# A change to a kernel

A Trainium2 kernel in raw Bass. Each change is traced through the code before it is run; then its result is given, and at the end why.

## The inputs

From the reference program:

~~~python
D_MODEL = 1024
BATCH = 1
SEQ = 1024
DEPTH = 2
D_MIX = D_MODEL
A_WIDTH = D_MIX // 2
A_GROUPS = 8
A_GDIM = A_WIDTH // A_GROUPS
CHUNK = 128
B_HEADS = 8
HEAD_DIM = (D_MIX - A_WIDTH) // B_HEADS
B_WIDTH = B_HEADS * HEAD_DIM
IDX_HEADS = 8
IDX_DIM = HEAD_DIM
TOPK_MAX = 256
Q_BLOCK = 128
ROPE_THETA = 10000.0
LN_EPS = 1e-5
ALPHA = (2.0 * DEPTH) ** 0.25
BETA = (8.0 * DEPTH) ** -0.25
SPLITS = (A_WIDTH, A_WIDTH, A_WIDTH, B_WIDTH, HEAD_DIM, HEAD_DIM, B_WIDTH,
          IDX_HEADS * IDX_DIM, IDX_DIM, IDX_HEADS)
D_IN = sum(SPLITS)
SPLIT_POINTS = tuple(int(p) for p in np.cumsum(SPLITS)[:-1])
DEPTH_2 = 1
GRID_W = 64
PLE_DIM = 256
ATT_HEADS = 8
ATT_KV_HEADS = 2
HEAD_DIM_2 = 128
DN_HEADS = 8
DN_DK = 128
DN_DV = 128
CONV_K = 5
CHUNK_2 = 64
EPS = 1e-6
ATT_W = ATT_HEADS * HEAD_DIM_2
KV_W = ATT_KV_HEADS * HEAD_DIM_2
DN_KW = DN_HEADS * DN_DK
DN_VW = DN_HEADS * DN_DV
_drawn_inputs = setup_inputs
def setup_inputs(seed=0):
    out = dict(first_inputs(seed))
    for name, value in second_inputs(seed + 1).items():
        if name != "x":
            out[name + "_2"] = value
    return out
def setup_inputs(seed=0):
    import zlib
    import numpy as np
    out = dict(_drawn_inputs(seed))
    spreads = {}
    factors = {'v_norm_g': 8.0,
     'v_norm_b': 8.0,
     'b_spatial': 8.0,
     'norm_pre_2': 2.885,
     'q_norm_2': 8.0,
     'k_norm_2': 8.0,
     'dn_norm_2': 21.26,
     'norm_post_2': 13.985,
     'ple_norm_2': 18.176}
    for name, (base, spread) in spreads.items():
        noise = np.random.default_rng([zlib.crc32(name.encode()), seed]).standard_normal(out[name].shape)
        drawn = base * np.exp(spread * noise) if base else spread * noise
        out[name] = __import__('jax').numpy.asarray(drawn.astype(out[name].dtype))
    for name, factor in factors.items():
        out[name] = (out[name] * factor).astype(out[name].dtype)
    return out
~~~

## The kernel

This version passes the check below. Parts that the changes do not touch are left out, as marked.

~~~python
from contextlib import ExitStack
import numpy as np
import concourse.bass as bass
from concourse import mybir
F32 = mybir.dt.float32
F32R = mybir.dt.float32r
I32 = mybir.dt.int32
U32 = mybir.dt.uint32
ALU = mybir.AluOpType
ACT = mybir.ActivationFunctionType
AX = mybir.AxisListType.X
P = 128
SEQ = 1024
D = 1024
NT = SEQ // P
KC = D // P
HALF = 512
DEPTH = 2
# ... lines 19 to 24 left out
FREE_BLOCKS = TOP // P
# ... lines 26 to 81 left out
        self.ps = keep.enter_context(nc.psum_tensor("psum", [P, 8, HALF], F32))
# ... lines 83 to 119 left out
class Conditioning:
    def __init__(self, k, jobs, wa, homes):
# ... lines 122 to 124 left out
        self.s_zero, self.s_bias, self.s_acc, self.s_col, self.s_kept = (k.sem(n) for n in (
# ... lines 126 to 152 left out
    def sum_columns(self, pe, j, dst):
        pe.wait_ge(self.s_acc, KC * (j + 1))
        for b in range(self.jobs[j][2] // P):
            mm = pe.matmul(dst[:, b:b + 1], self.acc[j][:, b, :], self.k.cst[:, C_ONE:C_ONE + 1], start=True, stop=True)
        mm.then_inc(self.s_col, 1)
    def sum_rows(self, pe, j, banks):
# ... lines 159 to 162 left out
        mm.then_inc(self.s_col, 1)
class FirstTile:
    def __init__(self, k, ctx, l):
# ... lines 166 to 169 left out
        self.hf = k.sb(ctx, f"hf_first_{l}", [P, KC, P], side="right")
# ... lines 171 to 174 left out
        (self.s_x, self.s_w, self.s_st, self.s_mv, self.s_pow, self.s_rstd, self.s_xn, self.s_xT, self.s_hf) = (
# ... lines 176 to 184 left out
    def stats(self, dve):
        dve.wait_ge(self.s_x, 16)
        for i in range(2):
            dve.bn_stats(self.st[:, i, :], self.x[:, i * HALF:(i + 1) * HALF]).then_inc(self.s_st, 1)
        dve.wait_ge(self.s_st, 2)
        dve.bn_aggr(self.mv[:, :], self.st[:, :, :]).then_inc(self.s_mv, 1)
# ... lines 191 to 204 left out
    def modulate(self, act):
        k, l = self.k, self.l
        act.wait_ge(self.s_xT, 1)
        for kc in range(KC):
            ins = act.activation(self.hf[:, kc, :], k.ps[:, kc // 4, (kc % 4) * P:(kc % 4 + 1) * P], ACT.Identity,
                                 bias=k.modcol[:, l, kc:kc + 1], scale=k.modcol[:, l, KC + kc:KC + kc + 1])
        ins.then_inc(self.s_hf, 1)
class InputsAhead:
    def __init__(self, k, ctx):
# ... lines 214 to 221 left out
        (self.s_np, self.s_sx, self.s_pow, self.s_rx, self.s_xn, self.s_xT, self.s_hf, self.s_hi, self.s_lo, self.s_st,
# ... lines 223 to 227 left out
    def lend(self, stg):
        self.raw = [stg[i // 2][:, (i % 2) * HALF:(i % 2 + 1) * HALF] for i in range(4)]
        self.x = [stg[2], self.x1]
        self.hf = stg[3]
# ... lines 232 to 247 left out
    def square(self, act, n):
# ... lines 249 to 251 left out
        act.activation(self.hf[:, :], self.x[n][:, :], ACT.Square, accum_out=self.ss[:, n:n + 1]).then_inc(self.s_sx, 1)
# ... lines 253 to 265 left out
    def scale(self, act):
# ... lines 267 to 269 left out
        for kc in range(KC):
            ins = act.activation(self.hf[:, kc * P:(kc + 1) * P], self.k.ps[:, kc // 4, (kc % 4) * P:(kc % 4 + 1) * P],
                                 ACT.Copy, scale=self.npre[:, kc:kc + 1])
        ins.then_inc(self.s_hf, 1)
        act.wait_ge(self.s_hf, 1)
        act.activation(self.hs0[:, 0], self.hf[:, :].rearrange("p (c q) -> p c q", q=P), ACT.Copy).then_inc(self.s_hi, 1)
    def split(self, dve):
        dve.wait_ge(self.s_hi, 1)
        dve.tensor_tensor(self.hs0[:, 1], self.hf[:, :].rearrange("p (c q) -> p c q", q=P), self.hs0[:, 0].bitcast(F32),
                          ALU.subtract).then_inc(self.s_lo, 1)
    def store_h(self, sp):
        sp.wait_ge(self.s_hf, 1)
        sp.dma_start(self.k.t["hTd"][:, :, 0:P], self.hf[:, :].rearrange("p (c q) -> p c q", q=P)).then_inc(self.s_st, 16)
def stage_conditioning(k, first):
    nc, t, ps = k.nc, k.t, k.ps
    with ExitStack() as ctx:
        acc = k.sb(ctx, "mod_acc", [P, 2 * KC, P])
        wa = [k.sb(ctx, f"wa{i}", [P, 2 * D]) for i in range(4)]
        cd = Conditioning(k, ((0, 0, 2 * D),), [w[:, :] for w in wa], (acc[:, :, :],))
# ... lines 289 to 300 left out
        def _(sp):
            sp.dma_start(c_col[:, :], t["c"].rearrange("a (p k) -> p (a k)", p=P)).then_inc(s_c, 16)
            cd.load(sp, 0)
            cd.load_bias(sp)
            cd.load(sp, 1)
# ... lines 306 to 308 left out
            for kc in range(2, KC):
                cd.load(sp, kc)
# ... lines 311 to 313 left out
        def _(pool):
            cd.clear(pool)
            first.rstd(pool)
        @block.tensor
        def _(pe):
            pe.wait_ge(s_const, 32)
            cd.sum_columns(pe, 0, ps[:, 5, 0:2 * KC])
            first.turn(pe)
        @block.scalar
        def _(act):
            act.wait_ge(s_c, 16)
            act.activation(k.cond[:, :], c_col[:, :], ACT.Silu).then_inc(s_cond, 1)
            act.wait_ge(s_ang, 1)
            act.activation(k.ropecs[:, :, :, :], red[:, :, :, :], ACT.Sin).then_inc(s_sin, 1)
            act.wait_ge(cd.s_col, 1)
            act.activation(k.modcol[:, 0, 0:KC], ps[:, 5, 0:KC], ACT.Copy)
            act.activation(k.modcol[:, 0, KC:], ps[:, 5, KC:2 * KC], ACT.Copy, bias=1.0).then_inc(cd.s_kept, 1)
            act.wait_ge(cd.s_kept, 1)
            first.modulate(act)
        @block.vector
        def _(dve):
            link = chainer(dve, s_ch)
            dve.wait_ge(s_cond, 1)
            for kc in range(2):
                cd.accumulate(dve, kc)
            dve.wait_ge(s_const, 32)
            link(dve.tensor_copy(pos[:, :], pos_i[:, :]))
            for n in range(NT):
                ins = dve.tensor_scalar(ang[:, n, :], k.cst[:, C_IF:C_IF + HD // 2], pos[:, n:n + 1], None, ALU.mult)
            link(ins)
            link(dve.tensor_scalar(turns[:, 0], ang[:, :, :], 1.0 / (2.0 * np.pi), None, ALU.mult))
            link(dve.tensor_scalar(turns[:, 1], turns[:, 0], 0.25, None, ALU.add))
            link(dve.tensor_scalar(turns[:, :], turns[:, :], 12582912.0, None, ALU.add))
            link(dve.tensor_scalar(wholef[:, :], turns[:, :], -12582912.0, None, ALU.add))
            c1 = 6.28125
            c2 = float(np.float32(np.round((2 * np.pi - c1) * 2 ** 20) / 2 ** 20))
            c3 = float(np.float32(2 * np.pi - c1 - c2))
            for n, src in ((0, 0), (1, 1)):
                link(dve.scalar_tensor_tensor(red[:, n], wholef[:, n], -c1, ang[:, :, :], ALU.mult, ALU.add))
            link(dve.scalar_tensor_tensor(red[:, :], wholef[:, :], -c2, red[:, :], ALU.mult, ALU.add))
            link(dve.scalar_tensor_tensor(red[:, :], wholef[:, :], -c3, red[:, :], ALU.mult, ALU.add))
            link(dve.tensor_scalar(red[:, 1], red[:, 1], float(np.pi / 2), None, ALU.add))
            dve.tensor_scalar(red[:, :], red[:, :], 3.1415925, -3.1415925, ALU.min, ALU.max).then_inc(s_ang, 1)
            for kc in range(2, KC):
                cd.accumulate(dve, kc)
            first.stats(dve)
            first.normalise(dve)
            dve.wait_ge(s_sin, 1)
            dve.tensor_copy(k.rope[:, 0, :, 0, :], k.ropecs[:, 1])
            dve.tensor_copy(k.rope[:, 0, :, 1, :], k.ropecs[:, 1])
            dve.tensor_scalar(k.rope[:, 1, :, 0, :], k.ropecs[:, 0], -1.0, None, ALU.mult)
            dve.tensor_copy(k.rope[:, 1, :, 1, :], k.ropecs[:, 0]).then_inc(s_tab, 1)
def stage_index_inputs(k, l, x_in, h, first):
    nc, t, ps = k.nc, k.t, k.ps
    XB = 2
    with ExitStack() as ctx:
        xb = [first.x[:, :], h.score[:, 0:D]]
        xn = xb
        hf = [first.hf[:, :, :], h.score[:, D:2 * D].rearrange("p (c q) -> p c q", c=KC)]
        wa = [h.score[:, (2 + i) * D:(3 + i) * D] for i in range(2)]
        w_qi, w_sm = first.w_qi, first.w_sm
        st = k.sb(ctx, f"st_{l}", [P, 2, 2, 6])
        mv = k.sb(ctx, f"mv_{l}", [P, NT, 2])
        rstd = k.sb(ctx, f"rstd_{l}", [P, NT])
        power = k.sb(ctx, f"power_{l}", [P, 1])
        rq = k.sb(ctx, f"rq_{l}", [P, HEADS, 2, HD // 2])
        rk = k.sb(ctx, f"rk_{l}", [P, 2, 2, HD // 2])
        sq = [k.sb(ctx, f"sq{i}_{l}", [P, HEADS, 2, HD]) for i in range(2)]
        sk = [k.sb(ctx, f"sk{i}_{l}", [P, 2, 2, 2, HD]) for i in range(2)]
        cosq = k.sb(ctx, f"cosq_{l}", [P, HEADS, 2, HD // 2])
        sinq = k.sb(ctx, f"sinq_{l}", [P, HEADS, 2, HD // 2])
        cosk = k.sb(ctx, f"cosk_{l}", [P, 2, 2, HD // 2])
        sink = k.sb(ctx, f"sink_{l}", [P, 2, 2, HD // 2])
        s_x = [k.sem(f"x_loaded{i}") for i in range(XB)]
        s_mv, s_rstd, s_xn, s_xT, s_hT = (k.sem(n) for n in ("mean_var", "rstd", "xn", "xT", "hT"))
        s_mm, s_rope, s_rT, s_out, s_ch, s_pow = (k.sem(n) for n in
                                                  ("projected", "roped", "ropedT", "kept", "dve_chain", "pow_chain"))
        s_hf, s_hi, s_lo = k.sem("hT_float"), k.sem("hT_hi"), k.sem("hT_lo")
        jobs = ((l + 1, 0, D), (l + 1, 1, D), (l, 2, D)) if l + 1 < DEPTH else ((l, 2, D),)
        mod_sum = k.sb(ctx, f"mod_sum_{l}", [P, KC, P])
        gates = [k.gate[:, i, :].rearrange("p (b q) -> p b q", q=P) for i in range(DEPTH)]
        homes = (gates[l + 1], mod_sum[:, :, :], gates[l]) if l + 1 < DEPTH else (gates[l],)
        cd = Conditioning(k, jobs, wa, homes)
        per_tile = cd.pieces // NT
        sums_at = {4: 0, 7: 1} if l + 1 < DEPTH else {}
        block = ctx.enter_context(nc.Block())
        def qbank(n):
# ... lines 401 to 406 stand in the diff
                if n > XB:
                    sp.wait_ge(s_xT, n - XB)
                sp.dma_start(xb[n % XB], x_in[n * P:(n + 1) * P, :]).then_inc(s_x[n % XB], 16)
                if n == 2:
                    cd.load_bias(sp)
                if n >= 2:
                    for r in range(per_tile * (n - 2), per_tile * (n - 1)):
                        cd.load(sp, r)
            for r in range(per_tile * (NT - 2), cd.pieces):
                cd.load(sp, r)
        @block.gpsimd
        def _(pool):
            pool.memset(power[:, :], -0.5).then_inc(s_pow, 1)
            pool.wait_ge(s_pow, 1)
            cd.clear(pool)
            def split_hT(n):
                pool.wait_ge(s_hi, n + 1)
                tk = slice(n * P, (n + 1) * P)
                pool.tensor_tensor(h.hT[:, 1, :, tk], hf[n % 2], h.hT[:, 0, :, tk].bitcast(F32),
                                   ALU.subtract).then_inc(s_lo, 1)
            for n in range(1, NT):
                pool.wait_ge(s_mv, n)
                pool.tensor_scalar(rstd[:, n:n + 1], mv[:, n, 1:2], LN_EPS, None, ALU.add).then_inc(s_pow, 1)
                pool.wait_ge(s_pow, n + 1)
                pool.tensor_tensor(rstd[:, n:n + 1], rstd[:, n:n + 1], power[:, :], ALU.pow).then_inc(s_rstd, 1)
                split_hT(n - 1)
            split_hT(NT - 1)
        @block.tensor
        def _(pe):
            def turn_x(n):
# ... lines 437 to 444 stand in the diff
                mm.then_inc(s_xT, 1)
            def project(n):
# ... lines 447 to 453 stand in the diff
                    pe.wait_ge(s_rope, n - 1)
                for kc in range(KC):
                    pe.matmul(qbank(n), hf[n % 2][:, kc, :], w_qi[:, kc, :],
                              start=(kc == 0), stop=(kc == KC - 1))
                if n:
                    pe.wait_ge(s_rope, n)
                for kc in range(KC):
                    mm = pe.matmul(kbank(n), hf[n % 2][:, kc, :], w_sm[:, kc, :],
                                   start=(kc == 0), stop=(kc == KC - 1))
                mm.then_inc(s_mm, 1)
            def turn_roped(n):
                pe.wait_ge(s_rope, n + 1)
                if n:
                    pe.wait_ge(s_out, n)
                turn_tile(pe, k, 2, sq[n % 2][:, :, :, :].rearrange("p h x d -> p (h x d)"), HEADS)
# ... lines 469 to 481 stand in the diff
        def _(act):
            def modulate(n):
                act.wait_ge(s_xT, n)
                if n >= 2:
                    act.wait_ge(s_mm, n - 1)
                    act.wait_ge(s_lo, n - 1)
                for kc in range(KC):
                    ins = act.activation(hf[n % 2][:, kc, :],
# ... lines 490 to 495 stand in the diff
                act.activation(h.qs[:, :, tk], ps[:, 2:4, :].rearrange("p a (j q) -> p (a j) q", j=4), ACT.Copy)
# ... lines 497 to 510 stand in the diff
            act.activation(k.gate[:, l, :], ps[:, 0:2, :].rearrange("p a b -> p (a b)"), ACT.Copy).then_inc(cd.s_kept, 1)
            keep_turned(NT - 1)
        @block.vector
        def _(dve):
            link = chainer(dve, s_ch)
            def stats(n):
                dve.wait_ge(s_x[n % XB], 16 * ((n + 1) // XB))
                dve.bn_stats(st[:, n % 2, 0, :], xb[n % XB][:, 0:HALF])
                link(dve.bn_stats(st[:, n % 2, 1, :], xb[n % XB][:, HALF:D]))
                dve.bn_aggr(mv[:, n, :], st[:, n % 2, :, :]).then_inc(s_mv, 1)
            def normalise(n):
                dve.wait_ge(s_rstd, n)
                dve.tensor_scalar(xn[n % 2][:, :], xb[n % XB][:, :], mv[:, n, 0:1], rstd[:, n:n + 1],
                                  ALU.subtract, ALU.mult).then_inc(s_xn, 1)
            def rope(n):
                dve.wait_ge(s_mm, n + 1)
                if n >= 2:
                    dve.wait_ge(s_rT, n - 1)
                src = qbank(n).rearrange("p (h a d) -> p h a d", h=HEADS, a=2)
                sm = kbank(n)
                srk = sm[:, 0:3 * HD].rearrange("p (h a d) -> p h a d", h=3, a=2)[:, 0:3:2]
                cos, sin = k.rope[:, 0, n], k.rope[:, 1, n]
                dve.tensor_tensor(cosq[:, :, :, :], src, bc(cos, 1, HEADS), ALU.mult)
                dve.tensor_tensor(cosk[:, :, :, :], srk, bc(cos, 1, 2), ALU.mult)
                for a in range(2):
                    dve.tensor_tensor(sinq[:, :, a, :], src[:, :, 1 - a, :], bc(sin[:, a], 1, HEADS), ALU.mult)
                    ins = dve.tensor_tensor(sink[:, :, a, :], srk[:, :, 1 - a, :], bc(sin[:, a], 1, 2), ALU.mult)
                link(ins)
                dve.tensor_copy(h.val[:, n, 0, :], sm[:, HD:2 * HD])
                dve.tensor_copy(h.val[:, n, 1, :], sm[:, HD:2 * HD])
                dve.tensor_scalar(h.widx[:, n, :], sm[:, 3 * HD:], float(HEADS ** -0.5), None, ALU.mult)
                dve.tensor_tensor(rq[:, :, :, :], cosq[:, :, :, :], sinq[:, :, :, :], ALU.add)
                link(dve.tensor_tensor(rk[:, :, :, :], cosk[:, :, :, :], sink[:, :, :, :], ALU.add))
                q64 = rq[:, :, :, :].rearrange("p h a d -> p h (a d)")
                k64 = bc(rk[:, :, :, :].rearrange("p h a d -> p h (a d)"), 2, 2)
                dve.tensor_copy(sq[n % 2][:, :, 0, :].bitcast(F32R), q64)
                link(dve.tensor_copy(sk[n % 2][:, :, 0].bitcast(F32R), k64))
                dve.tensor_tensor(sq[n % 2][:, :, 1, :].bitcast(F32R), q64, sq[n % 2][:, :, 0, :], ALU.subtract)
                link(dve.tensor_tensor(sk[n % 2][:, :, 1].bitcast(F32R), k64, sk[n % 2][:, :, 0], ALU.subtract))
                dve.engine_nop().then_inc(s_rope, 1)
# ... lines 551 to 570 stand in the diff
            rope(NT - 1)
def stage_select(k, l, h, block):
    nc, t, ps = k.nc, k.t, k.ps
    BLOCKS = range(FREE_BLOCKS, NT)
    NB = len(BLOCKS)
    SCORED = NB * HEADS
    CHUNKS = (Q0, V0, ZA0, U0, ZB0)
    OWN = NB - 2
    WIDE = SC_OFF[NB] - SC_OFF[OWN]
    HI_BITS = [float(1 << (16 + i)) for i in range(14, -1, -1)]
    LO_BITS = [float(1 << i) for i in range(15, -1, -1)]
    ROUNDS_AT = {7: 1, 9: 1, 10: 2, 11: 2, 12: 2, 13: 2, 14: 2, 17: 1, 18: 2, 20: 2, 21: 2, 22: 2, 25: 1, 26: 2, 27: 2,
                 28: 2, 29: 2, 30: 1}
    FIRST_ROUND = {j: sum(v for i, v in ROUNDS_AT.items() if i < j) for j in ROUNDS_AT}
    with ExitStack() as ctx:
        ring = h.qs[:, :, :].rearrange("p r (x n) -> p r x n", x=2)
        RING, STAGING, LEAD, TMP = HEADS, 3, 2, 4
        PRE_RING, PRE, PRE_TILES, LAG = 4, KC, NT // 2, 5
        SLICES = len(CHUNKS) * KC
        pre = k.sb(ctx, f"prering_{l}", [P, PRE_RING, 2, HALF], F32R)
        stg = [k.sb(ctx, f"stg{i}_{l}", [P, HALF]) for i in range(STAGING)]
        tmp = [k.sb(ctx, f"ptmp{i}_{l}", [P, HALF]) for i in range(TMP)]
        rboth = k.sb(ctx, f"rbuf_{l}", [P, 2, SEQ])
        rbuf = [rboth[:, i, :] for i in range(2)]
        low = rboth[:, :, :].rearrange("p a b -> p (a b)")[:, 0:WIDE]
        key = k.sb(ctx, f"key_{l}", [P, WIDE])
        wide = [slice(SC_OFF[OWN + b] - SC_OFF[OWN], SC_OFF[OWN + b + 1] - SC_OFF[OWN]) for b in range(2)]
        sign = k.sb(ctx, f"sign_{l}", [P, WIDE], mybir.dt.bfloat16)
        junk = k.sb(ctx, f"junk_{l}", [P, SC_OFF[-1]], mybir.dt.uint8)
        cnt = k.sb(ctx, f"cnt_{l}", [P, NB])
        sgn = k.sb(ctx, f"sgn_{l}", [P, NB])
        need = k.sb(ctx, f"need_{l}", [P, NB])
        cur = k.sb(ctx, f"cur_{l}", [P, NB], U32)
        cand = k.sb(ctx, f"cand_{l}", [P, NB], U32)
        kept = k.sb(ctx, f"kept_{l}", [P, NB], U32)
        wcnt, wneed, wstep, wbias, wnext, whigh, wlow = (k.sb(ctx, f"{n}_{l}", [P, 2]) for n in (
            "wcnt", "wneed", "wstep", "wbias", "wnext", "whigh", "wlow"))
        s_log, s_relu, s_acc, s_ch = (k.sem(n) for n in ("logits", "relu", "accumulated", "dve_chain"))
        s_w = [k.sem(f"w_loaded{i}") for i in range(STAGING)]
        s_st = [k.sem(f"stored{i}") for i in range(TMP)]
        s_hi, s_lo, s_used, s_mm, s_ev, s_pre = (k.sem(n) for n in (
            "w_hi", "w_lo", "slice_used", "projected", "evacuated", "early_slice_used"))
        s_key, s_rest, s_found, s_pc = (k.sem(n) for n in ("keys_ready", "low_used", "wide_found", "pool_chain"))
        s_bias = [k.sem(f"wide_bias{b}") for b in range(2)]
        s_cnt = [k.sem(f"wide_counted{b}") for b in range(2)]
        def place(n):
            return (0, n) if n < PRE else divmod(n - PRE, KC)
        def wait_slice(eng, j):
            c, kc = divmod(j, KC)
            if kc < KC - 1:
                eng.wait_ge(s_used, c * (KC - 1) + kc + 1)
            else:
                eng.wait_ge(s_mm, NT * (c + 1))
        def bank(m):
            return ps[:, (m + PRE_TILES) % NT, :]
        @block.sync
        def _(sp):
            w = t["w_in"][l].rearrange("(k p) n -> p k n", p=P)
            for n in range(PRE + SLICES):
                c, kc = place(n)
                if n >= STAGING:
                    sp.wait_ge(s_lo, n - STAGING + 1)
                sp.dma_start(stg[n % STAGING][:, :], w[:, kc, CHUNKS[c]:CHUNKS[c] + HALF]).then_inc(s_w[n % STAGING], 16)
        @block.tensor
        def _(pe):
            def early(q):
                kc, r = divmod(q, 3 * PRE_TILES)
                m, x = divmod(r, 3)
                if r == 0:
                    pe.wait_ge(s_lo, kc + 1)
                w_hi, w_lo = pre[:, kc % PRE_RING, 0, :], pre[:, kc % PRE_RING, 1, :]
                tk = slice(m * P, (m + 1) * P)
                lhs, rhs = ((h.hT[:, 0, kc, tk], w_hi), (h.hT[:, 0, kc, tk], w_lo), (h.hT[:, 1, kc, tk], w_hi))[x]
                mm = pe.matmul(bank(m), lhs, rhs, start=(kc == 0 and x == 0), stop=(kc == KC - 1 and x == 2))
                if kc == KC - 1:
                    if x == 2:
                        mm.then_inc(s_mm, 1)
                elif r == 3 * PRE_TILES - 1:
                    mm.then_inc(s_pre, 1)
            n = 0
# ... lines 651 to 668 left out
            for j in range(SLICES):
# ... lines 670 to 672 left out
                for m in range(0 if c else PRE_TILES, NT):
                    if kc == 0 and c:
                        pe.wait_ge(s_ev, (c - 1) * NT + m + 1)
                    if CHUNKS[c] == ZB0:
                        f, half = divmod(m, 2)
                        fs, cols = slice(f * P, (f + 1) * P), slice(half * HALF, (half + 1) * HALF)
                        pairs = [(w_hi[:, fs], h.hT[:, 0, kc, cols]), (w_hi[:, fs], h.hT[:, 1, kc, cols]),
                                 (w_lo[:, fs], h.hT[:, 0, kc, cols])]
                    else:
                        tk = slice(m * P, (m + 1) * P)
                        pairs = [(h.hT[:, 0, kc, tk], w_hi), (h.hT[:, 0, kc, tk], w_lo), (h.hT[:, 1, kc, tk], w_hi)]
# ... lines 684 to 690 left out
        def _(act):
            def w_hi(n):
# ... lines 693 to 704 left out
                act.activation(dst, stg[n % STAGING][:, :], ACT.Copy).then_inc(s_hi, 1)
# ... lines 706 to 724 left out
            def count_wide(r):
                for b in range(2):
                    act.wait_ge(s_bias[b], r + 1)
                    act.activation(sign[:, wide[b]], key[:, wide[b]], ACT.Sign, bias=wbias[:, b:b + 1],
                                   accum_out=wcnt[:, b:b + 1]).then_inc(s_cnt[b], 1)
            n = 0
            for i in BLOCKS:
                keys = (i + 1) * P
                for hd in range(HEADS):
# ... lines 734 to 737 left out
                    act.activation(rbuf[n % 2][:, 0:keys], src[:, 0:keys], ACT.Relu,
                                   scale=float(HD ** -0.5)).then_inc(s_relu, 1)
# ... lines 740 to 754 left out
        def _(pool):
            link = chainer(pool, s_pc)
            def w_lo(n):
                pool.wait_ge(s_hi, n + 1)
# ... lines 759 to 811 left out
        def _(dve):
# ... lines 813 to 832 left out
            def count(op, scalars, blocks):
                for b in blocks:
                    s1 = scalars if isinstance(scalars, float) else scalars[:, b:b + 1]
# ... lines 836 to 838 left out
            def finish(blocks):
# ... lines 840 to 846 left out
                link(dve.tensor_scalar(need[:, cols], cnt[:, cols], -1.0, float(TOP), ALU.mult, ALU.add))
# ... lines 848 to 858 left out
            link(dve.tensor_scalar(cnt[:, :], cnt[:, :], float(TOP), None, ALU.is_ge))
            for b in range(NB):
                other = float(sizes[b] - TOP + 1)
                ins = dve.tensor_scalar(need[:, b:b + 1], cnt[:, b:b + 1], float(TOP) - other, other, ALU.mult, ALU.add)
# ... lines 863 to 867 left out
            for b in range(2):
                dve.tensor_scalar(wneed[:, b:b + 1], need[:, OWN + b:OWN + b + 1], 2.0, -float(sizes[OWN + b]),
# ... lines 870 to 893 left out
def stage_attend(k, l, h, block, done, following):
    nc, t, ps = k.nc, k.t, k.ps
# ... lines 896 to 899 left out
    scale = float(HD ** -0.5)
    VALUE_SLOTS = 3
    ROWS = GH // 2 * P
    with ExitStack() as ctx:
# ... lines 904 to 931 left out
        s_in, s_hi, s_lo, s_mv, s_rstd, s_vc, s_vg, s_vn, s_uz, s_wm, s_mix, s_pow = (k.sem(n) for n in (
# ... lines 933 to 1134 left out
        def _(act):
            def exps(n):
                keys = (TILE[n // HEADS] + 1) * P
                act.wait_ge(s_nm, n + 1)
                act.activation(pm[n % PM][:, 0:keys], pm[n % PM][:, 0:keys], ACT.Exp, bias=nm[:, n:n + 1], scale=scale,
# ... lines 1140 to 1178 left out
        def _(pool):
            def low(m):
                pool.wait_ge(s_hi, m + 1)
# ... lines 1182 to 1208 left out
        def _(dve):
# ... lines 1210 to 1218 left out
            def rope_sum(m):
# ... lines 1220 to 1223 left out
                dve.tensor_copy(sq[m % 2][:, :, 0, :].bitcast(F32R),
                                gq[m % 2][:, :].rearrange("p (h d) -> p h d", h=HEADS)).then_inc(s_hi, 1)
            def mask(n):
                i = TILE[n // HEADS]
                keys = (i + 1) * P
                bias = (free_bias[:, (FREE_BLOCKS - 1 - i) * P:] if i < FREE_BLOCKS
# ... lines 1230 to 1234 left out
                dve.tensor_tensor_reduce(pm[n % PM][:, 0:keys], src, bias, 1.0, NEG, ALU.add, ALU.max,
# ... lines 1236 to 1336 left out
def stage_first_output(k, l, x_in, x_out, first, ahead, block, begun):
    nc, t, ps = k.nc, k.t, k.ps
    with ExitStack() as ctx:
# ... lines 1340 to 1464 left out
        def _(act):
# ... lines 1466 to 1488 left out
            if first:
                first.modulate(act)
# ... lines 1491 to 1520 left out
        def _(dve):
# ... lines 1522 to 1526 left out
            for n in range(NT + 1):
                if first and n == 7:
                    first.stats(dve)
# ... lines 1530 to 1533 left out
                if n < NT:
# ... lines 1535 to 1542 left out
                    link(dve.scalar_tensor_tensor(z[:, :], xb[n % 2][:, :], float(ALPHA), z[:, :], ALU.mult, ALU.add))
# ... lines 1544 to 1557 left out
def stage_attention_inputs(k, a, ahead):
    nc, t, ps = k.nc, k.t, k.ps
# ... lines 1560 to 1566 left out
    with ExitStack() as ctx:
# ... lines 1568 to 1571 left out
        hf = [k.sb(ctx, f"fhf{i}", [P, KC, P]) for i in range(2)]
# ... lines 1573 to 1586 left out
        (s_in, s_sx, s_rx, s_xn, s_xT, s_hf, s_hi, s_lo, s_whi, s_wlo, s_mm, s_sq, s_v, s_sum, s_rh, s_cd, s_rp, s_rT,
         s_kept, s_ch, s_pow) = (k.sem(n) for n in (
# ... lines 1589 to 1602 left out
        def _(sp):
# ... lines 1604 to 1615 left out
            def store_h(n):
                sp.wait_ge(s_hf, n)
                sp.dma_start(t["hTd"][:, :, n * P:(n + 1) * P], hf[n % 2][:, :, :]).then_inc(s_st[n % 2], 16)
# ... lines 1619 to 1675 left out
        def _(pe):
            def turn_x(n):
                if n >= 2:
                    pe.wait_ge(s_xn, n - 1)
                    pe.wait_ge(s_hf, n - 1)
                turn_tile(pe, k, 0, xb[n % 2], KC).then_inc(s_xT, 1)
            def turn_roped(n):
                pe.wait_ge(s_rp, n + 1)
                if n:
                    pe.wait_ge(s_kept, n)
# ... lines 1686 to 1708 left out
        def _(act):
# ... lines 1710 to 1715 left out
            def scale_h(n):
# ... lines 1717 to 1720 left out
                for kc in range(KC):
                    ins = act.activation(hf[n % 2][:, kc, :], ps[:, kc // 4, (kc % 4) * P:(kc % 4 + 1) * P], ACT.Copy,
                                         scale=npre[:, kc:kc + 1])
                ins.then_inc(s_hf, 1)
# ... lines 1725 to 1737 left out
            def keep_turned(n):
# ... lines 1739 to 1743 left out
                act.activation(a.qT[:, :, n * P:(n + 1) * P],
                               ps[:, 5:8, :].rearrange("p a b -> p (a b)")[:, KVH * P:(KVH + QH) * P]
                               .rearrange("p (j q) -> p j q", j=QH), ACT.Copy).then_inc(s_kept, 1)
# ... lines 1747 to 1773 left out
        def _(dve):
# ... lines 1775 to 1778 left out
            def split_h(n):
                dve.wait_ge(s_hf, n)
                if n >= 2:
                    dve.wait_ge(s_mm, last(n - 2) + 1)
                dve.tensor_copy(hs[n % 2][:, 0], hf[n % 2][:, :, :]).then_inc(s_hi, 1)
                dve.wait_ge(s_hi, n)
                dve.tensor_tensor(hs[n % 2][:, 1], hf[n % 2][:, :, :], hs[n % 2][:, 0].bitcast(F32),
# ... lines 1786 to 1833 left out
def stage_dense_attention(k, a, branch):
    nc, t, ps = k.nc, k.t, k.ps
    N = NT * QH
    G = QH // KVH
    scale = float(D2 ** -0.5)
    THREE = ((0, 0), (0, 1), (1, 0))
    with ExitStack() as ctx:
# ... lines 1841 to 1929 left out
        def _(act):
# ... lines 1931 to 1934 left out
            def exps(n):
# ... lines 1936 to 1939 left out
                act.activation(pm[n % 3][:, :], src, ACT.Exp, bias=nm[:, n:n + 1], scale=scale,
# ... lines 1941 to 2057 left out
def stage_branch(k, yT, w_branch, gate_off, silu_off, mix_out, y_in=None, mix_in=None, ahead=None, conv=None, first=None):
    nc, t, ps = k.nc, k.t, k.ps
# ... lines 2060 to 2065 left out
    with ExitStack() as ctx:
# ... lines 2067 to 2079 left out
        s_hi, s_lo, s_hhi, s_hlo, s_yhi, s_ylo = (k.sem(n) for n in ("w_hi", "w_lo", "hT_hi", "hT_lo", "y_hi", "y_lo"))
# ... lines 2081 to 2162 left out
        def _(act):
# ... lines 2164 to 2176 left out
            for n in range(DONE, SLICES):
# ... lines 2178 to 2180 left out
                act.activation(ring[:, n % RING, 0, :], stg[n % STAGING][:, :], ACT.Copy).then_inc(s_hi, 1)
# ... lines 2182 to 2184 left out
            if ahead:
                for half in range(2):
                    n = SLICES + half
                    act.wait_ge(s_w[n % STAGING], loads(n, STAGING))
                    act.activation(ahead.w0[:, 0, half * HALF:(half + 1) * HALF], stg[n % STAGING][:, :],
                                   ACT.Copy).then_inc(s_hi, 1)
# ... lines 2191 to 2196 left out
        def _(pool):
            for n in range(DONE, SLICES):
# ... lines 2199 to 2207 left out
                pool.wait_ge(s_hi, n + 1 - DONE)
                pool.tensor_tensor(ring[:, n % RING, 1, :], stg[n % STAGING][:, :], ring[:, n % RING, 0, :].bitcast(F32),
                                   ALU.subtract).then_inc(s_lo, 1)
            if ahead:
                for half in range(2):
                    n = SLICES + half
                    at = slice(half * HALF, (half + 1) * HALF)
                    pool.wait_ge(s_hi, n + 1 - DONE)
# ... lines 2216 to 2307 left out
def make_decay(act, sc, cum, st, r):
# ... lines 2309 to 2311 left out
    for h in range(HG):
        ins = act.activation(sc.gap[r][:, h, :], sc.Rb[r][:, h, :], ACT.Relu, scale=-1.0, bias=cum[:, h:h + 1])
# ... lines 2314 to 2342 left out
def stage_conv(k, hg, hs, d, sc, ahead, block):
    nc, t, ps = k.nc, k.t, k.ps
# ... lines 2345 to 2351 left out
    with ExitStack() as ctx:
# ... lines 2353 to 2367 left out
        if decays:
# ... lines 2369 to 2379 left out
            s_jin, s_jhi, s_jlo, s_jmm, s_beta, s_z, s_e, s_g, s_cum, s_all, s_exp, s_ea = (k.sem(n) for n in (
                "decay_inputs", "decay_w_hi", "decay_w_lo", "decay_projected", "beta", "z", "exp", "g", "sums", "factors",
# ... lines 2382 to 2390 left out
        names = ("inputs", "tapsT", "taps", "pads", "projected", "raw", "convolved", "silu", "turned", "squares", "sums",
# ... lines 2392 to 2461 left out
        def _(pe):
# ... lines 2463 to 2475 left out
            def project(c):
                pe.wait_ge(s_wlo, c - BASE + 1)
                if ahead and c == BASE:
                    pe.wait_ge(s_copied, 1)
                for u in range(2 * c, 2 * c + 2):
                    pe.wait_ge(s_raw, u - 3)
                    for kc in range(KC):
                        part(u, kc)
# ... lines 2484 to 2580 left out
            for c in range(2, C):
                project(c)
# ... lines 2583 to 2602 left out
        def _(act):
# ... lines 2604 to 2665 left out
            def soft_decays():
# ... lines 2667 to 2674 left out
                act.activation(e, e, ACT.Ln, bias=1.0).then_inc(s_e, 1)
# ... lines 2676 to 2719 left out
        def _(pool):
# ... lines 2721 to 2761 left out
            pool.tensor_scalar(d.rq[:, :, :], d.rq[:, :, :], float(D2 ** -0.5), None, ALU.mult).then_inc(s_pc, 1)
# ... lines 2763 to 2875 left out
def stage_delta(k, hg, d, sc, block, last, following):
    nc, t, ps = k.nc, k.t, k.ps
    h0 = hg * HG
    B16 = P // BLK
    with ExitStack() as ctx:
# ... lines 2881 to 2950 left out
        def halves(r):
            lo, hi = slice(0, 64), slice(64, P)
            return (lo, hi) if r == 0 else (hi, lo)
# ... lines 2954 to 3024 left out
        def _(pe):
# ... lines 3026 to 3060 left out
            def last_left(st):
                for r in range(2):
                    pe.wait_ge(s_half, 2 * st + r + 1)
                for h in range(HG):
                    for r in range(2):
                        lo, hi = halves(r)
                        mm = pe.matmul(lbank(r)[hi, h, lo], NLT[st % 3][r][lo, h, hi], T[r][lo, h, lo], start=True, stop=True)
                        if h == HG - 1:
                            mm.then_inc(s_Xp, 1)
            def last_right(st):
                for r in range(2):
                    pe.wait_ge(s_X, 3 * 2 * st + 4 + r + 1)
                for h in range(HG):
                    for r in range(2):
                        lo, hi = halves(r)
                        mm = pe.matmul(lbank(r)[lo, h, hi], X[r][hi, h, lo], TT[st % 3][r][hi, h, hi], start=True, stop=True)
# ... lines 3077 to 3179 left out
        def _(act):
# ... lines 3181 to 3197 left out
            def keep_x(st, r, s):
# ... lines 3199 to 3204 left out
                if s == 2:
                    lo, hi = halves(r)
                    act.activation(X[r][hi, :, lo], lbank(r)[hi, :, lo], ACT.Copy).then_inc(s_X, 1)
                else:
                    act.activation(low(X[r], r, s), low(lbank(r), r, s), ACT.Copy).then_inc(s_X, 1)
            def merge_half(st, r):
                act.wait_ge(s_mg, 4 * st + 2 + r + 1)
                for b in (0, 64):
                    lo, hi = slice(b, b + 32), slice(b + 32, b + 64)
                    rows, cs = (lo, hi) if r == 0 else (hi, lo)
                    ins = act.activation(TT[st % 3][r][rows, :, cs], lbank(r)[rows, :, cs], ACT.Copy)
                ins.then_inc(s_half, 1)
            def merge_last(st, r):
                act.wait_ge(s_Y, 3 * 2 * st + 4 + r + 1)
                lo, hi = halves(r)
                act.activation(TT[st % 3][r][lo, :, hi], lbank(r)[lo, :, hi], ACT.Copy).then_inc(s_last, 1)
# ... lines 3221 to 3228 left out
            def next_hi():
# ... lines 3230 to 3233 left out
                for i, (raw, hi, lo) in enumerate(split):
                    act.wait_ge(s_nl[i], 16)
                    act.activation(hi, raw, ACT.Copy).then_inc(s_nhi, 1)
# ... lines 3237 to 3307 left out
        def _(pool):
# ... lines 3309 to 3367 left out
            def next_lo():
                for i, (raw, hi, lo) in enumerate(split):
                    pool.wait_ge(s_nhi, i + 1)
                    pool.tensor_tensor(lo, raw, hi.bitcast(F32), ALU.subtract).then_inc(s_nlo, 1)
# ... lines 3372 to 3562 left out
    nc, t, ps = k.nc, k.t, k.ps
# ... lines 3564 to 3706 left out
    nc, t, ps = k.nc, k.t, k.ps
# ... lines 3708 to 3854 left out
def build(nc, t):
    keep = ExitStack()
    with keep:
# ... lines 3858 to 3861 left out
        with ExitStack() as first:
            k.modcol = k.sb(first, "modcol", [P, DEPTH, 2 * KC])
# ... lines 3864 to 3870 left out
            for l in range(DEPTH):
# ... lines 3872 to 3875 left out
                with ExitStack() as layer:
                    base = k.nc.sbuf_base
                    h = Layer(k, layer)
                    with ExitStack() as projecting:
                        h.hT = k.sb(projecting, f"hT_{l}", [P, 2, KC, SEQ], F32R)
# ... lines 3881 to 3978 left out
~~~

## The check

Each version is built for the chip and then run in the instruction-level simulator with its race detector on. The run must end, and the outputs must be finite and agree with the reference within bounds. A version can fail by a data race, a semaphore race, a deadlock, NaN or inf, wrong values, a read of memory that it has not written, or a refusal by the build. The simulator fills memory that was never written with NaN and refuses most reads of bytes that still belong to an earlier tile.

## Change 1, to the kernel above

~~~diff
--- before.py
+++ after.py
@@ -401,6 +401,7 @@
             return ps[:, 4 + n % 2, :]
         def kbank(n):
             return ps[:, 6, 256 * (n % 2):256 * (n % 2) + SMALL]
+        sums = ps[:, 6, 256 - KC:256]
         @block.sync
         def _(sp):
             for n in range(1, NT):
@@ -437,8 +438,6 @@
                 pe.wait_ge(s_xn, n)
                 if n > 1:
                     pe.wait_ge(s_hf, n - 1)
-                if n - 1 in sums_at:
-                    pe.wait_ge(cd.s_kept, sums_at[n - 1] + 1)
                 for kc in range(KC):
                     mm = pe.transpose(ps[:, kc // 4, (kc % 4) * P:(kc % 4 + 1) * P],
                                       xn[n % 2][:, kc * P:(kc + 1) * P], k.cst[:, C_ID:C_ID + P])
@@ -447,7 +446,9 @@
                 if n:
                     pe.wait_ge(s_hf, n)
                 if n in sums_at:
-                    cd.sum_columns(pe, sums_at[n], ps[:, 0, 0:KC])
+                    if sums_at[n]:
+                        pe.wait_ge(cd.s_kept, sums_at[n])
+                    cd.sum_columns(pe, sums_at[n], sums)
                 if n == 0:
                     pe.wait_ge(first.s_w, 48)
                 if n >= 2:
@@ -469,13 +470,12 @@
                 mm = turn_tile(pe, k, 7, sk[n % 2][:, :, :, :, :].rearrange("p a x c d -> p (a x c d)"), 4)
                 mm.then_inc(s_rT, 1)
             for n in range(NT):
-                project(n)
                 if n + 1 < NT:
                     turn_x(n + 1)
+                project(n)
                 if n:
                     turn_roped(n - 1)
-            if sums_at:
-                pe.wait_ge(cd.s_kept, len(sums_at))
+            pe.wait_ge(s_hf, NT - 1)
             cd.sum_rows(pe, len(jobs) - 1, ps[:, 0:2, :])
             turn_roped(NT - 1)
         @block.scalar
@@ -490,6 +490,10 @@
                                          ps[:, kc // 4, (kc % 4) * P:(kc % 4 + 1) * P], ACT.Identity,
                                          bias=k.modcol[:, l, kc:kc + 1], scale=k.modcol[:, l, KC + kc:KC + kc + 1])
                 ins.then_inc(s_hf, 1)
+                act.wait_ge(s_hf, n)
+                hi(n)
+            def hi(n):
+                act.activation(h.hT[:, 0, :, n * P:(n + 1) * P], hf[n % 2], ACT.Copy).then_inc(s_hi, 1)
             def keep_turned(n):
                 act.wait_ge(s_rT, n + 1)
                 tk = slice(n * P, (n + 1) * P)
@@ -497,14 +501,15 @@
                 turned = ps[:, 7, :].rearrange("p (a x q) -> p a x q", a=2, x=2)
                 act.activation(h.ks[:, :, tk], turned[:, 0], ACT.Copy)
                 act.activation(h.kis[:, :, tk], turned[:, 1], ACT.Copy).then_inc(s_out, 1)
+            hi(0)
             for n in range(NT):
+                if n + 1 < NT:
+                    modulate(n + 1)
                 if n in sums_at:
                     j = sums_at[n]
                     act.wait_ge(cd.s_col, j + 1)
-                    act.activation(k.modcol[:, l + 1, KC * j:KC * (j + 1)], ps[:, 0, 0:KC], ACT.Copy,
+                    act.activation(k.modcol[:, l + 1, KC * j:KC * (j + 1)], sums, ACT.Copy,
                                    bias=float(j)).then_inc(cd.s_kept, 1)
-                if n + 1 < NT:
-                    modulate(n + 1)
                 if n:
                     keep_turned(n - 1)
             act.wait_ge(cd.s_col, len(jobs))
@@ -551,20 +556,17 @@
             def gather(n, x):
                 if x < per_tile:
                     cd.accumulate(dve, per_tile * n + x)
-            def hi(n):
-                if n:
-                    dve.wait_ge(s_hf, n)
-                dve.tensor_copy(h.hT[:, 0, :, n * P:(n + 1) * P], hf[n % 2]).then_inc(s_hi, 1)
+            stats(1)
             for n in range(NT):
                 if n + 1 < NT:
-                    stats(n + 1)
                     normalise(n + 1)
                 if n:
                     gather(n - 1, 0)
-                hi(n)
-                if n:
                     gather(n - 1, 1)
                     rope(n - 1)
+                if n + 2 < NT:
+                    stats(n + 2)
+                if n:
                     gather(n - 1, 2)
             for x in range(3):
                 gather(NT - 1, x)
~~~

### Trace

1. The hunks in order.
 - New `sums = ps[:, 6, 256 - KC:256]`: bank 6, columns 248 to 255.
 - `turn_x` loses its wait on `cd.s_kept`.
 - `project` waits on `cd.s_kept` for job 1 only, and the column sums go to `sums` instead of bank 0.
 - The PE loop runs `turn_x(n + 1)` before `project(n)`. Before `sum_rows`, the wait on `s_kept` becomes `pe.wait_ge(s_hf, NT - 1)`.
 - ACT gains `hi(n)`, which writes `h.hT[:, 0]` and increments `s_hi`. `modulate(n + 1)` moves ahead of the kept sums, which are now read from bank 6.
 - DVE loses `hi`. `stats(1)` runs ahead of the loop, and `stats(n + 2)` follows `rope(n - 1)`.

2. Do the sums overlap kbank bytes? HD is 64, and SMALL spans two 64-wide pieces, one more 64-wide piece and 8 index weights, 200 columns by `SPLITS`. kbank covers 0:200 or 256:456, so columns 248:256 are disjoint from both, all within one 2 KiB bank.

3. Do the `start=True` matmuls of the sums damage an open accumulation group? They run in `project(4)` and `project(7)`, before that trip's kbank group starts and after the previous one stopped. No group in bank 6 is open. Clearing bits leaves the data of kbank(n-1) intact, so values survive on this count.

4. Is the first turn free of deadlock? PE trip 0: `turn_x(1)` waits `s_xn` 1. DVE runs `stats(1)` and then `normalise(1)`, which needs `s_rstd` 1; pool gives it after `s_mv` 1 and before `split_hT(0)`. No cycle. A middle trip, n=4: `turn_x(5)` needs `s_xn` 5 and `s_hf` 4. `normalise(5)` sits at DVE trip 4 behind `rope(2)`, which needs `s_mm` 3 from `project(2)`, already issued. `modulate(5)` needs `s_xT` 5, `s_mm` 4 and `s_lo` 4, which come from `project(3)` and `split_hT(3)`; the latter needs `s_hi` 4 from `hi(3)`. All of these come earlier. The last trip, n=7, has no turn and needs `s_hf` 7.

5. Can the loads stall with `stats` moved? `x(m)` is queued after pieces up to 3(m-2)-1. If the ring of two `wa` slots is what gates them, the last of these needs piece 3(m-3), which is `gather(m-3, 0)` at DVE trip m-2. `stats(m)` is in that same trip, after the gather. `cd.load` itself is left out, but this order leaves no cycle. The x load waits `s_xT` m-2, supplied by the turn.

6. Slot contents: `stats(n+2)` reads `xb[n % 2]`, filled only after `s_xT` n, while `normalise(n+1)` writes the other slot. `st[n % 2]` is reused two tiles later, behind the `s_rstd` wait in `normalise(n+1)`, which pool gives only after the `s_mv` of a later `bn_aggr` than the one that read it. No damage appears here.

7. `hi` on ACT: `act.wait_ge(s_hf, n)` covers the same-engine read after write of `hf[n % 2]`. `hi(0)` reads `first.hf`, written by ACT and counted by `first.s_hf` in an earlier block. An SBUF-to-SBUF Copy into an F32R tile is a legal ScalarE operation. `s_hi` has ACT as its only incrementer, with counts 1 to 8 in order, and pool's `s_hi` n+1 fits. Overwriting `hf[n % 2]` waits on `s_mm` n-1 and `s_lo` n-1, so both outside readers are finished.

8. Banks 0 and 1: `turn_x(n+1)` waits `s_hf` n, so `modulate(n)` has read. The sums have left bank 0, hence the dropped `s_kept` wait protects nothing there. Before `sum_rows`, `s_hf` 7 covers the last modulate. Reuse of `sums` for job 1 is closed by `pe.wait_ge(cd.s_kept, 1)`.

9. Bank 6 has another user: `rope(3)` on DVE reads `kbank(3)`, columns 256:456 of bank 6, on all partitions. Is the sum in `project(4)` ordered after it? PE's waits before the sum are `s_xn` 5, `s_hf` 4 and `s_acc` 8. `s_xn` 5 comes from `normalise(5)` at DVE trip 4, before `rope(3)` in that trip. With three pieces per tile, piece 7 is `gather(2, 1)` at trip 3, also before `rope(3)`. ACT's `s_hf` 4 does not depend on `rope(3)` either. The waits that would order it, `pe.wait_ge(s_rope, n - 1)` (value 3, only `rope(2)`) and `pe.wait_ge(s_rope, n)` (value 4), stand after `cd.sum_columns`. So the PE writes to bank 6 and the DVE reads of bank 6 are unordered.

10. Does that matter with disjoint columns? The Trainium skill's PSUM page states that two engines on the same bank and quadrant at once raise a collision even on disjoint columns, read against read included, and that guarding must be by bank × quadrant. The kbank halves alternate, yet PE still waits for `s_rope` n before kbank(n), a wait that bytes alone would not require.

11. The ACT read of `sums`: at ACT trip 4 it follows `modulate(5)` and `hi(5)`, then waits `s_col` 1. `rope(3)` may be reading bank 6 on DVE then: DVE goes through two gathers and into `rope(3)`, while ACT goes through eight activations and a 1024-element copy. Nothing orders the two reads. PE's kbank(4) matmuls need `s_rope` 4 but no `s_kept`, so they may write bank 6 while ACT reads it. Trip 7 repeats all three pairs with `rope(6)` and kbank(7).

12. Does an old edge cover kbank(4) against ACT's read? The removed wait in `turn_x` held PE only after `project(4)`, when the sums lived in bank 0. In the new code the next wait on `s_kept` is in `project(7)`. The gap stays open.

13. Weighing: values, byte ranges, accumulation bits and progress all hold. What remains is unordered access to PSUM bank 6 in layer 0: PE sum against DVE rope, ACT read against DVE rope, and ACT read against PE kbank. All of these are missing on every schedule as ordering, though actual overlap in time depends on durations. The forecast is a report of a PSUM bank conflict at tile 4; the remaining doubt is whether the detector judges banks or only bytes and real overlap.

Verdict before the run: it fails with a data race (chance of passing: 24 in 100).

### Result

The version failed with a data race.

~~~text
PsumBankConflict: PSUM bank conflict (core 0): DVE READ(psum) and the earlier PE WRITE(psum) both use PSUM bank 6, partitions 0-31, and nothing orders them: the earlier instruction is PE instruction #171 and engine DVE is only synchronized with PE instructions through #144.
Prior Instruction I-505 :  PE Matmult out=[dt.float32@psum_set+3326:[[4096, 128], [1, 1]]] in=[dt.float32@cst_set+128:[[1072, 128], [1, 1]], dt.float32@gate_set+1792:[[2048, 128], [1, 128]]] start_tensor_calc=True stop_tensor_calc=True tile_size=(128, 128) tile_position=(0, 0) 
Current Instruction I-953 : DVE TensorTensor out=[dt.float32@cosk_0_set:[[128, 128], [1, 128]]] in=[dt.float32@psum_set+3328:[[4096, 128], [128, 2], [1, 64]], dt.float32@rope_set+192:[[1024, 128], [0, 2], [1, 64]]] op=AluOpType.mult 
~~~

## Trying a fix

Step 9 found this conflict: offset 3326 is column 254 of bank 6, one of `sums`, written as I-505 (PE #171), and I-953 reads `kbank(3)` from 3328. PE #144 is as far as DVE is synchronized. Step 11's two pairs need the same cure.

~~~diff
--- before.py
+++ after.py
@@ -446,8 +446,4 @@
                 if n:
                     pe.wait_ge(s_hf, n)
-                if n in sums_at:
-                    if sums_at[n]:
-                        pe.wait_ge(cd.s_kept, sums_at[n])
-                    cd.sum_columns(pe, sums_at[n], sums)
                 if n == 0:
                     pe.wait_ge(first.s_w, 48)
@@ -459,4 +455,7 @@
                 if n:
                     pe.wait_ge(s_rope, n)
+                if n in sums_at:
+                    cd.sum_columns(pe, sums_at[n], sums)
+                    pe.wait_ge(cd.s_kept, sums_at[n] + 1)
                 for kc in range(KC):
                     mm = pe.matmul(kbank(n), hf[n % 2][:, kc, :], w_sm[:, kc, :],
~~~

`s_rope` n now puts `rope(n - 1)` before the sum and, through `s_col`, before ACT's read; `s_kept` then holds `kbank(n)` until that read ends. The new wait cannot close a cycle: `modulate(n + 1)` needs only `turn_x(n + 1)`, `project(n - 1)` and `split_hT(n - 1)`, all ahead of it. The old wait before job 1 is subsumed, since PE has already waited for count 1. Some risk remains in left-out code or a fault hidden so far. Chance of passing: 88 in 100.

The patched version passed the check.

The run confirms that `s_rope` n before the sum and `s_kept` before the `kbank(n)` matmuls leave nothing for the check to report; the patched version was not run on a chip. The patch cures all three pairs and keeps `sums` in bank 6. At tiles 4 and 7 it gives up the freedom of the `kbank(n)` matmuls to run while ACT keeps the sums. Neither edit was tested alone.

## Why change 1 failed

The deciding rule is the one that the PSUM page of the Trainium skill supports: two engines may not use one bank and quadrant unordered, even at disjoint columns. Before the change the sums lay in bank 0, which the printed DVE code of this stage does not read; PE wrote them behind `s_hf`, and the `s_kept` waits in `turn_x` and before `sum_rows` held the bank until ACT had kept them.

A chip is exposed too: the page measured error 1004 and mostly wrong reader data for overlapping TensorE writes and VectorE reads, disjoint columns included. Whether the two overlap in time here was not run.

The trace in hindsight. The forecast was right. Steps 9 and 10 decided it: the missing order and the bank rule. The result settles step 13's doubt: the checker judges by bank and ordering, since the two accesses share no bytes. The further pairs in step 11, the ACT read against `rope(3)` and against the `kbank(4)` matmuls, and the repeats at tile 7, follow from the code but are not named by the message. The patched version orders all of them, with the sums still in bank 6. Step 5 rested partly on the left-out `cd.load`.

To carry over. When a PSUM result moves into the free columns of a bank in use, check every other engine's access to that bank in the same 32-partition quadrants and find the wait that orders each one, because disjoint columns do not separate them.
